# A change to a kernel

A Trainium2 kernel in raw Bass. Each change is traced through the code before it is run; then its result is given, and at the end why.

## The inputs

From the reference program:

~~~python
D_MODEL = 1024
BATCH = 1
SEQ = 256
DEPTH = 2
M_HEADS = 4
M_HEAD_DIM = 128
M_WIDTH = M_HEADS * M_HEAD_DIM
M_CONV = 4
M_CHUNK = 128
M_INIT = -1e30
ROPE_DIM = 64
ROPE_THETA = 10000.0
S_HEADS = 8
S_HEAD_DIM = ROPE_DIM
S_WIDTH = S_HEADS * S_HEAD_DIM
S_KV_RANK = 256
IDX_HEADS = 4
IDX_DIM = ROPE_DIM
IDX_TOPK_MAX = 256
S_QBLOCK = 64
DA_HEADS = 4
DA_HEAD_DIM = ROPE_DIM
DA_V_DIM = 2 * DA_HEAD_DIM
DA_WIDTH = DA_HEADS * DA_V_DIM
DA_QBLOCK = 128
N_BRANCH = 3
BRANCH_WIDTH = 512
FF_DIM = ((8 * D_MODEL + 3 * 256 - 1) // (3 * 256)) * 256
EPS = 1e-6
_SEG_SIZES = (
    2 * M_WIDTH,
    M_WIDTH,
    M_WIDTH,
    2 * M_HEADS,
    S_WIDTH,
    S_KV_RANK,
    IDX_HEADS * IDX_DIM,
    IDX_DIM,
    IDX_HEADS,
    2 * DA_HEADS * DA_HEAD_DIM,
    2 * DA_HEADS * DA_HEAD_DIM,
    DA_WIDTH,
    N_BRANCH * D_MODEL,
)
IN_COLS = sum(_SEG_SIZES)
RET_HEADS = 4
RET_QK_DIM = D_MODEL // RET_HEADS
RET_V_DIM = 2 * RET_QK_DIM
RET_V_TOTAL = RET_HEADS * RET_V_DIM
def setup_inputs(seed=0):
    out = dict(first_inputs(seed))
    for name, value in second_inputs(seed + 1).items():
        if name != "x":
            out[name + "_2"] = value
    return out
def setup_inputs(seed=0):
    import zlib
    import numpy as np
    out = dict(_drawn_inputs(seed))
    spreads = {}
    factors = {'b_gate': 2.691,
     'dsa_kv_norm_g': 3.349,
     'dsa_q_norm_g': 3.19,
     'dsa_k_norm_g': 8.0,
     'norm_ffn0_2': 3.4,
     'norm_final_2': 22.844,
     'norm_mix0_2': 4.488,
     'norm_mix1_2': 8.0,
     'norm_ffn1_2': 64.0}
    for name, (base, spread) in spreads.items():
        noise = np.random.default_rng([zlib.crc32(name.encode()), seed]).standard_normal(out[name].shape)
        drawn = base * np.exp(spread * noise) if base else spread * noise
        out[name] = __import__('jax').numpy.asarray(drawn.astype(out[name].dtype))
    for name, factor in factors.items():
        out[name] = (out[name] * factor).astype(out[name].dtype)
    return out
~~~

## The kernel

This version passes the check below. Parts that the changes do not touch are left out, as marked.

~~~python
import math
from contextlib import ExitStack
import numpy as np
import concourse.bass as bass
from concourse import mybir
F32 = mybir.dt.float32
F32R = mybir.dt.float32r
I32 = mybir.dt.int32
ALU = mybir.AluOpType
ACT = mybir.ActivationFunctionType
AX = mybir.AxisListType
P = 128
D = 1024
KT = D // P
SEQ = 256
TT = SEQ // P
DEPTH = 2
# ... lines 18 to 27 left out
C_QK, C_V, C_O, C_IF = 0, 1024, 1536, 2048
C_SQ, C_CKV, C_IQ, C_IK, C_IW, C_DQ, C_DK, C_DV, C_G = 2056, 2568, 2824, 3080, 3144, 3148, 3660, 4172, 4684
IN_COLS = 7756
FF1 = 2816
RH = 4
D_FF = 3584
NE = 8
UNIT = 2048
RING = 6
# ... lines 37 to 43 stand in the diff
PARAMS = 6
GROUPS = D_FF // HALF
EXPERT_SPLIT = NE * 6 * GROUPS
ZW = IN_COLS - C_O + 4
ZF = TT * ZW
# ... lines 49 to 62 left out
class Signal:
    def __init__(self, name, sem):
        self.name, self.sem = name, sem
        self.marked, self.seen = 0, {}
    def tick(self, n=1):
        self.marked += n
        return n
class Engine:
    def __init__(self, eng, name, points):
        self.eng, self.name = eng, name
        self.points, self.at_point = points, {}
    def next(self, sig, n=1):
        sig.seen[self.name] = sig.seen.get(self.name, 0) + n
        return sig.seen[self.name]
    def latest(self, sig):
        return sig.marked
    def point(self, name, sig):
        i = self.at_point[name, sig.name] = self.at_point.get((name, sig.name), -1) + 1
        return self.points[name][i][sig.name]
def build(nc, a, out, token_rows, expert_rows):
    ctx = ExitStack()
    with ctx:
        def sb(name, shape, dt=F32):
            return ctx.enter_context(nc.sbuf_tensor(name, shape, dt))
        def signal(name):
            return Signal(name, ctx.enter_context(nc.semaphore(name)))
# ... lines 89 to 95 left out
        x = sb("x_resid", [P, TT, D])
# ... lines 97 to 108 left out
        fin_g = ybuf[:, K2_COLS:K2_COLS + D]
# ... lines 110 to 133 left out
        with ExitStack() as room:
            oT_high = room.enter_context(nc.sbuf_tensor("oT_high", [P, 2 * KT, SEQ], F32R))
            xs_low = oT_high[:, 0:KT, :]
            xnT_low = oT_high[:, KT:2 * KT, :]
        xs = sb("xs", [P, TT, D])
        xnT = sb("xnT", [P, KT, SEQ])
# ... lines 140 to 156 left out
        with ExitStack() as ffns:
# ... lines 158 to 160 left out
            split = fx("split", [P, SPLITS, 2, UNIT])
# ... lines 162 to 184 left out
        at_gates = 4 * (C_G - C_O)
# ... lines 186 to 191 left out
        gates_high = [overlay("gates_high0", 4 * (C_IF - C_O), [P, UNIT], F32R),
                      overlay("gates_high1", at_tile + 4 * (C_IF - C_O), [P, UNIT], F32R),
                      overlay("gates_high2", at_heads + 4 * UNIT, [P, UNIT], F32R)]
        spare_high = [overlay(f"spare_high{i}", i * at_tile + at_gates + 4 * D, [P, UNIT], F32R) for i in range(TT)]
        gate_in_high = overlay("gate_in_high", at_heads, [P, KT, SEQ], F32R)
# ... lines 197 to 203 left out
        rk = xnT
# ... lines 205 to 207 left out
        ysb = xnT[:, :, :].rearrange("p (s k) t -> p s (k t)", s=2)
        R_LOGIT, R_RANK, R_M0, R_M1, R_TMP, R_MASK, R_GATE, R_SLOT = range(8)
        zeros = table2[:, 0:D]
        def gathered(c, tt):
            return table2[:, tt * D:(tt + 1) * D] if c else xs[:, tt, :]
# ... lines 213 to 223 left out
        for_act = signal("bank_for_act")
        for_dve = signal("bank_for_dve")
        act_freed = signal("act_emptied")
        dve_freed = signal("dve_emptied")
        high_act = signal("weights_high")
        half_high = signal("half_unit_high")
        half_low = signal("half_unit_low")
        low_made = signal("weights_low")
# ... lines 232 to 238 stand in the diff
        dve_step = signal("dve_step")
        setup_dve = signal("setup_by_dve")
        squares = signal("squares_summed")
        mean_sq = signal("mean_square")
        root = signal("root")
# ... lines 244 to 290 left out
        def place_split(m, shape):
            k, c = shape
            return [split[:, split_place(m), i, 0:k * c].rearrange("p (k c) -> p k c", k=k) for i in range(2)]
# ... lines 294 to 301 left out
                whole = [late_halves[h % HALVES][:, i * (UNIT // 2):(i + 1) * (UNIT // 2)] for i in range(2)]
            else:
                whole = [halves[:, half_place(h), i, :] for i in range(2)]
            return [w.rearrange("p (k c) -> p k c", k=KT) for w in whole] if by_column else whole
        def column_place(c):
# ... lines 307 to 317 stand in the diff
        z_v, z_o = (C_V, 512), (C_O, 512)
        z_if_sq, z_ckv, z_index, z_dq, z_dk, z_dv = [(C_IF + 440 * i, min(440, C_G - C_IF - 440 * i)) for i in range(6)]
        def score_bank(j):
            return (0, P, range(j, 8, 2)) if j < 2 else (1, SEQ, range(j // 4 * 4 + j % 2, j // 4 * 4 + 4, 2))
        groups1 = [(512 * i, 512) for i in range(5)] + [(2560, 256)]
# ... lines 323 to 335 left out
        def _(eng):
# ... lines 337 to 346 left out
            place_free = {}
# ... lines 348 to 371 left out
                    unit_read.append((half_low, h + 1))
                eng.wait_ge(half_low.sem, h + 1)
                return place_half(h, by_column)
            def take_column(shape):
# ... lines 376 to 383 stand in the diff
                eng.wait_ge(column_low.sem, c + 1)
                whole = (column_place(c)[:, 0:k * width], ring_low[:, n % RING, 0:k * width])
                return [v.rearrange("p (k c) -> p k c", k=k) for v in whole]
            def half_done(ins=None, sig=None):
                if ins is not None:
                    ins.then_inc(used.sem, used.tick())
                half_read.append((sig or used, (sig or used).marked))
# ... lines 391 to 393 left out
            def fill(pool):
                i = turn.get(pool, 0)
# ... lines 396 to 399 left out
            def hand(ins, b, who):
                sig, banks = (for_act, act_banks) if who == "act" else (for_dve, dve_banks)
                ins.then_inc(sig.sem, sig.tick())
                banks.append(b)
                last[b] = [(act_freed if who == "act" else dve_freed, sig.marked)]
# ... lines 405 to 407 left out
            def mm(o, l, r, first, final, **kw):
                return nc.tensor.matmul(o, l, r, start=first, stop=final, **kw)
            def point(name):
                points.setdefault(name, []).append(
                    {act_freed.name: for_act.marked, dve_freed.name: for_dve.marked})
            def read(ins, units):
                if ins is not None:
                    ins.then_inc(used.sem, used.tick())
                    unit_read.extend([(used, used.marked)] * units)
            def read_by(sig, units):
                unit_read.extend([(sig, sig.marked)] * units)
            def columns_done(sig, units):
                read_by(sig, units)
                column_read.extend([(sig, sig.marked)] * units)
            def split_done(sig, units):
                split_read.extend([(sig, sig.marked)] * units)
            def mm3(o, l, r, first, final):
                mm(o, l(0), r(0), first, False)
# ... lines 426 to 438 left out
            def norm_transposes(late=False, idle=(0, 0)):
# ... lines 440 to 444 left out
                for kp in range(4):
                    if late and kp % 2 == 0:
                        eng.wait_ge(dve_freed.sem, half_added[kp // 2])
# ... lines 448 to 450 left out
            def give_low(b):
                last[b].append((x_low, x_low.marked + x_low.tick()))
# ... lines 453 to 458 left out
            def input_split():
# ... lines 460 to 464 left out
                inputs_at[0] = x_low.marked - 3
            def turn_residual(h):
                eng.wait_ge(dve_freed.sem, half_added[h])
                turn_input(x, (2 * h, 2 * h + 1), HIGH if h else ALL)
                if h == 0:
                    inputs_at[0] = x_low.marked - 1
# ... lines 471 to 475 left out
            def feature_split(who):
# ... lines 477 to 486 left out
                half_done(sig=for_act if who == "act" else for_dve)
            def chunk_split(who):
# ... lines 489 to 498 left out
                half_done(sig=for_act)
            def to_x_split(lhs, ntile, ready, name="out"):
# ... lines 501 to 512 left out
                for h in range(2):
# ... lines 514 to 523 left out
                    half_added[h] = for_dve.marked
                half_done(sig=for_dve)
# ... lines 526 to 529 left out
            def xnT_wait():
                point("xnT")
                eng.wait_ge(act_freed.sem, pe.point("xnT", act_freed))
                eng.wait_ge(dve_freed.sem, pe.point("xnT", dve_freed))
            def xn_tile(k, tt):
                return xnT[:, k, tt * P:(tt + 1) * P]
            def chunk_tiles(n, bias=None):
                views = [take((4, n)), take((4, n))]
                for tt in range(TT):
                    b = fill(ALL)
                    if bias is not None:
                        mm(bank[b][:, 0:n], bias_row[:, bias:bias + 1].broadcast_to([P, P]), bias_parts[:, 0:n], True, False)
                    for k in range(KT):
                        ins = mm(bank[b][:, 0:n], xn_tile(k, tt), views[k // 4][:, k % 4, :],
                                 k == 0 and bias is None, k == KT - 1)
                    hand(ins, b, "act")
                    if tt == TT - 1:
                        read_by(for_act, 2)
                    yield
            def chunk(n):
                for _ in chunk_tiles(n):
# ... lines 551 to 553 left out
            def gate_part(i, k):
                return xnT_low[:, k, :] if i else gate_in_high[:, k, :]
            def split_chunk(n, part, bias=None):
                b = [fill(ALL) for _ in range(TT)]
                for u in range(2):
                    if bias is not None and u == 0:
                        for tt in range(TT):
                            mm(bank[b[tt]][:, 0:n], bias_row[:, bias:bias + 1].broadcast_to([P, P]), bias_parts[:, 0:n],
                               True, False)
                    w = take_column((4, n))
                    ins = []
                    for tt in range(TT):
                        c = slice(tt * P, (tt + 1) * P)
                        for k in range(4 * u, 4 * u + 4):
                            ins.append(mm3(bank[b[tt]][:, 0:n], lambda i: part(i, k)[:, c], lambda i: w[i][:, k % 4, :],
                                           k == 0 and bias is None, k == KT - 1))
                    if u == 0:
                        ins[-1].then_inc(used.sem, used.tick())
                        columns_done(used, 1)
                    else:
                        hand(ins[3], b[0], "act")
                        hand(ins[7], b[1], "act")
                        columns_done(for_act, 1)
                    yield
            def split_feature_major(who):
# ... lines 579 to 587 left out
                columns_done(for_act, 2)
            def feature_major(who, tiles=4):
                views = [take((4, 512)), take((4, 512))]
                for fp in range(2):
                    b = fill(ALL)
                    for f in range(2):
                        for k in range(KT):
                            c = (2 * fp + f) * P
                            ins = mm(bank[b][:, f * SEQ:(f + 1) * SEQ], views[k // 4][:, k % 4, c:c + P],
                                     xnT[:, k, :], k == 0, k == KT - 1)
                    hand(ins, b, who)
                read_by(for_act if who == "act" else for_dve, 2)
# ... lines 600 to 606 left out
            def gate_or_up(n, who, big=None, between=None, after_unit=None):
                b = [fill(LOW), fill(LOW)]
                shape = (4, 512) if n == 512 else (8, 256)
                for first in range(0, KT, shape[0]):
                    w = take_split(shape)
                    def body(tt):
                        c = slice(tt * P, (tt + 1) * P)
                        ins = []
                        for k in range(first, first + shape[0]):
                            input_ready(k)
                            ins.append(mm3(bank[b[tt]][:, 0:n], lambda i: parts[:, i, k, c],
                                           lambda i: w[i][:, k - first, :], k == 0, k == KT - 1))
                        return ins
                    if big is not None and inputs_at[0]:
                        eng.wait_ge(x_low.sem, inputs_at[0] + (first + shape[0]) // 2 - 1)
                        if first + shape[0] == KT:
                            inputs_at[0] = 0
                    if between is not None and first == 0:
                        body(1)
                        between()
# ... lines 627 to 629 left out
                    if first + shape[0] < KT:
# ... lines 631 to 636 left out
                split_done(for_act if who == "act" else for_dve, 1)
                point("gate" if who == "act" else "up")
            def turn_hidden(n, big=None, pool=LOW):
                eng.wait_ge(dve_freed.sem, pe.point("up", dve_freed))
# ... lines 641 to 648 left out
                for tt in (1, 0):
                    last[b[tt]].append((hidden_low, hidden_low.marked + hidden_low.tick()))
                    low_banks.append(b[tt])
            def turn_first(n, big=None):
                turn_hidden(n, big, HIGH)
                hidden_at[0] = hidden_low.marked
            def down_split(n, first, ends, big=None, units=(0, 1)):
                eng.wait_ge(hidden_low.sem, hidden_at[0])
                for u in units[:n // 256]:
                    w = take_split((2, 1024))
                    def body(tt):
                        c = slice(tt * P, (tt + 1) * P)
                        return [mm3(bank[4 + 2 * tt + h][:, :], lambda i: hidden(i, ends)[:, f, c],
                                    lambda i: w[i][:, f % 2, h * HALF:(h + 1) * HALF],
                                    first and f == 0, ends and f == n // P - 1)
# ... lines 664 to 668 left out
                if ends and n // 256 - 1 in units:
# ... lines 670 to 674 left out
                    split_done(for_dve if big is None else for_act, 1)
            def before_last(n, n_last, big=None):
# ... lines 677 to 679 left out
                hidden_at[0] = hidden_low.marked
            def ffn(groups):
                for i, (_, n) in enumerate(groups):
                    if i > 1:
                        turn_hidden(groups[i - 1][1])
                        hidden_at[0] = hidden_low.marked
                    gate_or_up(n, "act", between=None if i else lambda: turn_residual(1),
# ... lines 687 to 702 left out
            def layer(li):
# ... lines 704 to 709 left out
                def columns(z_chunk, name=None, split=False):
                    if split:
                        for _ in split_chunk(z_chunk[1], mix_part):
                            pass
                    else:
                        chunk(z_chunk[1])
                    if name:
                        point(name)
# ... lines 718 to 724 stand in the diff
                        pass
                columns(z_ckv, "ckv", True)
                columns(z_index, "index", True)
                eng.wait_ge(kvn_dve.sem, pe.next(kvn_dve))
                transposes(lambda i: yb[:, i % 2, (i // 2) * P:(i // 2 + 1) * P], 4, "dve")
                point("ckvT")
                columns(z_if_sq, "sq", True)
                eng.wait_ge(dve_freed.sem, pe.point("ckvT", dve_freed))
# ... lines 733 to 740 left out
                read_by(for_act, 1)
# ... lines 742 to 780 left out
                def turn_branch(parts=False):
                    for half in range(2):
                        transposes(lambda i: yb[:, i % 2, (2 * half + i // 2) * P:(2 * half + i // 2 + 1) * P], 4,
                                   "act")
                        if parts:
                            point("branch part")
                            give_low(last_bank[0])
                    point("branch")
# ... lines 789 to 791 left out
                def branch(br):
                    eng.wait_ge(act_freed.sem, pe.point("branch", act_freed))
                    views = [take((2, 1024)), take((2, 1024))]
                    for h in range(2):
                        for tt in range(TT):
                            if br == 2 and (h, tt) == (1, 1):
                                turn_merged(0)
                            b = fill(ALL)
                            for k in range(4):
                                ins = mm(bank[b][:, :], yT[:, br, k, tt * P:(tt + 1) * P],
                                         views[k // 2][:, k % 2, h * HALF:(h + 1) * HALF], k == 0, k == 3)
                            hand(ins, b, "dve")
                    read_by(for_dve, 2)
                def split_branch():
                    eng.wait_ge(act_freed.sem, pe.point("branch", act_freed))
                    eng.wait_ge(x_low.sem, x_low.marked)
                    w = [take_column((2, 1024)) for _ in range(2)]
                    for h in range(2):
                        for tt in range(TT):
                            b = fill(ALL)
                            for k in range(4):
                                ins = mm3(bank[b][:, :], lambda i: y1_part[i][:, k, tt * P:(tt + 1) * P],
# ... lines 814 to 819 stand in the diff
                head_scores(0)
                columns(z_dk, "dk")
                columns(z_dv, "dv")
                def turn_probs(j):
                    eng.wait_ge(prob_act.sem, 12 * li + j + 1)
                    transposes(lambda i: pbuf[:, j, i * P:(i + 1) * P], 4, "act")
# ... lines 826 to 841 stand in the diff
                    for i, h in enumerate(hs):
                        for s in range(tt + 1):
                            c = (i * (tt + 1) + s) * P
                            ins = mm(bank[bo][:, h * HD:(h + 1) * HD], pT[:, j % 2, c:c + P],
# ... lines 846 to 865 stand in the diff
                steps = [(0, 0), (1, 0), (1, 1)]
                def turn_diff(tt, jj):
                    eng.wait_ge(diff_dve.sem, pe.next(diff_dve))
                    transposes(lambda i: pbuf[:, 2 * (tt + jj), i * P:(i + 1) * P], 4, "act")
                    point("pT")
                turn_diff(*steps[0])
                next(between)
                next(between, None)
                half_free.append((for_act, for_act.marked))
                eng.wait_ge(act_freed.sem, pe.point("dv", act_freed))
# ... lines 876 to 888 left out
                branch(0)
                half_free.append((for_dve, for_dve.marked))
                eng.wait_ge(yb_dve.sem, pe.next(yb_dve))
                turn_branch()
                branch(2)
                half_free.append((mrg_dve, 2 * li + 2))
                merged_at = x_low.marked - 1
                def merged_ready(k):
                    if k == 1:
                        turn_merged(1)
                        half_free.append((for_act, for_act.marked))
# ... lines 900 to 925 left out
            def mlstm_values():
                eng.wait_ge(act_freed.sem, pe.point("v", act_freed))
                for h in range(4):
                    eng.wait_ge(dve_freed.sem, pe.point("weights", dve_freed))
# ... lines 930 to 956 left out
            for h in range(RH):
                eng.wait_ge(dve_freed.sem, pe.point("ret_w", dve_freed))
# ... lines 959 to 976 left out
            o_at = x_low.marked - 2 * (RH - 1) + 1
# ... lines 978 to 1014 left out
            eng.wait_ge(dve_freed.sem, pe.point("slots", dve_freed))
# ... lines 1016 to 1062 left out
            def combine(big, ends=False):
# ... lines 1064 to 1070 left out
                with eng.If(big):
                    for out in outs:
                        product(1, out, first=True, final=False)
                        product(0, out, first=False, final=True).then_inc(for_dve.sem, 1)
                with eng.Else():
                    for out in outs:
                        hand(product(0, out, first=True, final=True), out[0], "dve")
# ... lines 1078 to 1083 left out
            inputs_at[0] = x_low.marked - 3
            for e in range(NE):
                for i in range(GROUPS):
# ... lines 1087 to 1093 left out
                    elif i:
                        down_split(HALF, i == 1, False, big)
                        turn_hidden(HALF, big)
                        hidden_at[0] = hidden_low.marked
# ... lines 1098 to 1109 left out
                if e + 1 < NE:
                    inputs_at[0] = x_low.marked - 3
            combine(big_before, True)
        @block.scalar
        def _(eng):
# ... lines 1115 to 1119 left out
            def take():
                eng.wait_ge(for_act.sem, act.next(for_act))
# ... lines 1122 to 1140 left out
            def square(order):
                for tt, h in order:
                    if points_x[0]:
                        eng.wait_ge(dve_freed.sem, act.point("x", dve_freed))
# ... lines 1145 to 1172 left out
            def column_highs(count):
                for _ in range(count):
                    c = nth_column[0]
                    nth_column[0] += 1
                    n, size = unit_of_column[c]
                    eng.wait_ge(loaded[n % RING].sem, 16 * (n // RING + 1))
                    for sig, value in column_free[c]:
                        eng.wait_ge(sig.sem, value)
                    A(column_place(c)[:, 0:size], ring[:, n % RING, 0:size],
                      ACT.Copy).then_inc(column_high.sem, column_high.tick())
# ... lines 1183 to 1185 left out
            def norm(gain, evacuate=None, order=BY_TILE):
# ... lines 1187 to 1189 left out
                if evacuate is None:
                    evac_features(gain, xnT, (0, 2))
# ... lines 1192 to 1194 left out
            def expert_high(units, first=dense_splits):
                for _ in range(units):
# ... lines 1197 to 1199 left out
                    if m - SPLITS >= first:
                        sig, value = split_read[m - SPLITS]
                        eng.wait_ge(sig.sem, value)
                    A(split[:, split_place(m), 0, :], ring[:, n % RING, :],
# ... lines 1204 to 1213 left out
            def ffn_act(groups, gain, first):
# ... lines 1215 to 1217 left out
                def highs_to(count):
                    count = first + min(count, total)
                    expert_high(max(0, count - nth_split[0]), first)
# ... lines 1221 to 1235 left out
                assert nth_split[0] == first + total
# ... lines 1237 to 1263 left out
            def layer(li):
                norm(G_MIX + 8 * li, order=BY_TILE[2:] + BY_TILE[:2] if li else BY_TILE)
                eng.wait_ge(act_freed.sem, act.point("xnT", act_freed))
                eng.wait_ge(dve_freed.sem, act.point("xnT", dve_freed))
                for i in range(2):
                    A(mix_high[i][:, :, :], xnT[:, 4 * i:4 * i + 4, :], ACT.Copy).then_inc(mix_high_made.sem, mix_high_made.tick())
                column_highs(2)
                for c in range(4):
                    copy(cpad[:, 2 * c:2 * c + 2, 3:SEQ + 3], view=lambda b: b[:, :].rearrange("p (f t) -> p f t", f=2))
                    if c in (1, 3):
                        column_highs(2)
                def z_evac(col, n, func=ACT.Copy):
                    for tt in range(TT):
                        b = take()
# ... lines 1278 to 1284 stand in the diff
                    roots(o, i)
                def turned_heads(first):
                    for w in (first, first + 1):
                        for half in range(2):
                            copy(hT4[:, w, 2 * half:2 * half + 2, :].rearrange("p f t -> p (f t)"))
                def exps(highs_at=None):
                    for j in range(6):
                        if j == highs_at:
                            column_highs(1)
                        tt, ns, hs = score_bank(j)
                        eng.wait_ge(score_dve.sem, act.next(score_dve))
                        for i, h in enumerate(hs):
                            h += 8 * tt
                            s = pbuf[:, j, i * ns:(i + 1) * ns]
                            ins = A(s, s, ACT.Exp, bias=nmax[:, h:h + 1], accum_out=psum_row[:, 0, h:h + 1])
                        ins.then_inc(prob_act.sem, prob_act.tick())
                z_evac(*z_ckv)
                column_highs(2)
# ... lines 1303 to 1320 left out
                A(f, f, ACT.Ln, bias=1.0).then_inc(logf_act.sem, logf_act.tick())
                roots(hsum[:, 2, kB:kY], hsum[:, 1, kB:kY])
                for tt in range(TT):
                    copy(v_ext[:, tt, :, 0:M_DH], view=lambda b: b[:, :].rearrange("p (h d) -> p h d", h=4))
                z_evac(*z_o, ACT.Sigmoid)
                turned_heads(0)
                z_evac(*z_dq)
                exps()
# ... lines 1329 to 1352 stand in the diff
                    eng.wait_ge(dve_freed.sem, act.point("exponents", dve_freed))
# ... lines 1354 to 1365 stand in the diff
                column_highs(1)
                def last_gates(tts, i):
                    for tt in tts:
                        b = take()
                        A(zc(tt, gate_column(2) + i * HALF, HALF), b[:, :],
# ... lines 1371 to 1437 left out
            first = layer_splits * DEPTH
            expert_high(1, first)
# ... lines 1440 to 1442 left out
            expert_high(1, first)
            ffn_act(groups2, G_FFN0, first)
# ... lines 1445 to 1450 left out
            for c in range(4):
                half_highs(2)
                eng.wait_ge(dve_freed.sem, act.point("conv2 B", dve_freed))
# ... lines 1454 to 1462 left out
            evac_features(G_FFN1, xnT, (0, 2))
# ... lines 1464 to 1475 left out
        def _(eng):
# ... lines 1477 to 1479 left out
            def take():
                eng.wait_ge(for_dve.sem, dve.next(for_dve))
# ... lines 1482 to 1486 left out
            def emptied(ins):
                ins.then_inc(dve_freed.sem, dve_freed.tick())
                eng.wait_ge(dve_freed.sem, dve.latest(dve_freed))
# ... lines 1490 to 1496 left out
            def norm_inverse():
                eng.wait_ge(squares.sem, dve.next(squares))
                then(V.tensor_tensor(xsum[:, 0, :], xhalf[:, 0, :], xhalf[:, 1, :], ALU.add))
                mean_squares(xsum[:, 1, :], xsum[:, 0, :], D)
# ... lines 1501 to 1503 left out
            def evac_features(gain):
                for kp in (1, 3):
                    b = take()
                    for j in range(2):
                        k = 2 * kp + j
                        o, i = xnT[:, k, :], b[:, j * SEQ:(j + 1) * SEQ]
# ... lines 1510 to 1513 left out
                    ins.then_inc(dve_freed.sem, dve_freed.tick())
# ... lines 1515 to 1521 left out
            def lows(gain, dst=parts, pairs=range(4)):
                for kp in pairs:
# ... lines 1524 to 1526 left out
                    for j in range(2):
                        k = 2 * kp + j
                        ins = V.scalar_tensor_tensor(dst[:, 1, k, :], b[:, j * SEQ:(j + 1) * SEQ],
                                                     gcol[:, gain + k:gain + k + 1], dst[:, 0, k, :].bitcast(F32),
                                                     ALU.mult, ALU.subtract)
                    ins.then_inc(x_low.sem, 1)
            def weights_low(units):
                for _ in range(units):
# ... lines 1535 to 1537 left out
                    V.tensor_tensor(split[:, split_place(m), 1, :], ring[:, n % RING, :],
                                    split[:, split_place(m), 0, :].bitcast(F32),
                                    ALU.subtract).then_inc(low_made.sem, low_made.tick())
            nth_half = [0]
            def half_lows(count):
                for _ in range(count):
# ... lines 1544 to 1548 left out
                    V.tensor_tensor(low, half_of(n, j, by_column), high.bitcast(F32),
                                    ALU.subtract).then_inc(half_low.sem, half_low.tick())
# ... lines 1551 to 1554 left out
            def turned_low(kp):
# ... lines 1556 to 1559 left out
                V.tensor_tensor(low, b[:, :], high.bitcast(F32), ALU.subtract).then_inc(x_low.sem, 1)
            def add_to_x(order=BY_TILE):
                for tt, h in order:
# ... lines 1563 to 1565 left out
                    ins.then_inc(dve_freed.sem, dve_freed.tick())
                eng.wait_ge(dve_freed.sem, dve.latest(dve_freed))
# ... lines 1568 to 1572 left out
            def hidden_product(n, normed=True):
                eng.wait_ge(act_freed.sem, dve.point("gate", act_freed))
                for tt in (1, 0):
# ... lines 1576 to 1581 left out
                    ins.then_inc(dve_freed.sem, dve_freed.tick())
            def hidden_lows(n, late):
                eng.wait_ge(act_freed.sem, dve.point("turned", act_freed))
                for tt in (1, 0):
# ... lines 1586 to 1588 left out
                    V.tensor_tensor(low, b[:, 0:n].rearrange("p (f t) -> p f t", t=P), high.bitcast(F32),
                                    ALU.subtract).then_inc(hidden_low.sem, 1)
# ... lines 1591 to 1658 left out
            def setup():
# ... lines 1660 to 1675 left out
                V.tensor_tensor(low, bstage[32:32 + DEPTH * 6, :], low.bitcast(F32),
                                ALU.subtract).then_inc(bias_made.sem, bias_made.tick())
                eng.wait_ge(lam_act.sem, dve.next(lam_act))
                for li in range(DEPTH):
                    lam_init = 0.8 - 0.6 * math.exp(-0.3 * li)
                    then(V.tensor_tensor(lam[:, 2, li:li + 1], lam[:, 1, 2 * li + 1:2 * li + 2], lam[:, 1, 2 * li:2 * li + 1],
                                         ALU.subtract))
                    then(V.tensor_scalar(lam[:, 3, li:li + 1], lam[:, 2, li:li + 1], lam_init, None, ALU.subtract))
# ... lines 1684 to 1694 left out
            def mlstm_scans():
# ... lines 1696 to 1698 left out
                then(V.scalar_tensor_tensor(f, f, 0.0, rowf[:, ROW_LOG, :], ALU.min, ALU.subtract))
                then(V.tensor_tensor_scan(total, one, f, 0.0, ALU.mult, ALU.add))
                then(V.tensor_tensor(key, i, total, ALU.subtract))
                then(V.tensor_tensor_scan(cm, one, key, NEG, ALU.mult, ALU.max))
                then(V.scalar_tensor_tensor(rowf[:, ROW_FLOOR, :], total, -1.0, cm, ALU.mult, ALU.subtract))
# ... lines 1704 to 1706 left out
            def column_lows(count):
                for _ in range(count):
                    c = nth_column[0]
                    nth_column[0] += 1
                    n, size = unit_of_column[c]
                    eng.wait_ge(column_high.sem, c + 1)
                    V.tensor_tensor(ring_low[:, n % RING, 0:size], ring[:, n % RING, 0:size],
                                    column_place(c)[:, 0:size].bitcast(F32),
                                    ALU.subtract).then_inc(column_low.sem, column_low.tick())
            def mix_lows():
                for i in range(2):
                    eng.wait_ge(mix_high_made.sem, dve.next(mix_high_made))
                    V.tensor_tensor(xs_low[:, 4 * i:4 * i + 4, :], xnT[:, 4 * i:4 * i + 4, :], mix_high[i][:, :, :].bitcast(F32),
                                    ALU.subtract)
            def convolve(li):
                for f in range(KT):
                    if f == 4:
                        column_lows(2)
                    if f == 6:
                        column_lows(2)
# ... lines 1727 to 1746 left out
            def mlstm_weights():
                b = take()
                V.tensor_copy(floor[:, 0:5:4, :],
                              b[:, 0:16].rearrange("p (a c) -> p a c", a=2)).then_inc(dve_freed.sem, dve_freed.tick())
                for h in range(M_HEADS):
# ... lines 1752 to 1754 left out
                    ins.then_inc(dve_freed.sem, dve_freed.tick())
# ... lines 1756 to 1759 left out
                    ins.then_inc(dve_freed.sem, dve_freed.tick())
            def mlstm_values():
                eng.wait_ge(floor_act.sem, dve.next(floor_act))
                for h in range(M_HEADS):
# ... lines 1764 to 1768 left out
                    then(V.tensor_scalar(d, nd[:, :, 128], -1.0, None, ALU.mult))
                    then(V.tensor_tensor(d, nd[:, :, 128], d, ALU.max))
                    then(V.tensor_tensor(d, d, fl, ALU.max))
                    then(V.reciprocal(r, d))
                    for tt in range(TT):
# ... lines 1774 to 1779 stand in the diff
                    ins = V.tensor_tensor(yb[:, tt, :], yb[:, tt, :], zc(tt, C_O, HALF), ALU.mult)
                ins.then_inc(yb_dve.sem, yb_dve.tick())
            def top_keys():
                for tt in range(TT):
                    n, o = (P, 0) if tt == 0 else (SEQ, P)
# ... lines 1785 to 1807 left out
                    then(V.tensor_scalar(m, m, 1.0, -NEG, ALU.subtract, ALU.mult))
# ... lines 1809 to 1822 left out
            def layer(li):
# ... lines 1824 to 1828 left out
                column_lows(2)
# ... lines 1830 to 1840 left out
                def rope_from_z(col, i):
                    for tt in range(TT):
                        c = kA + 25 * tt + 8 * i
                        rope(zc(tt, col, 512), 8, tt, hsum[:, 3, c:c + 8], qk_gain[:, (0, 2, 3)[i], li, :],
                             done=rope_dve if tt else None)
# ... lines 1846 to 1853 left out
                column_lows(2)
# ... lines 1855 to 1860 left out
                ins.then_inc(dve_freed.sem, dve_freed.tick())
# ... lines 1862 to 1873 left out
                rope_from_z(C_SQ, 0)
# ... lines 1875 to 1886 left out
                eng.wait_ge(act_freed.sem, dve.point("dq", act_freed))
                z_sums(((1, (C_DQ, 8, HD)),))
                eng.wait_ge(act_freed.sem, dve.point("dk", act_freed))
                z_sums(((2, (C_DK, 8, HD)),))
# ... lines 1891 to 1907 stand in the diff
                    ins.then_inc(dve_freed.sem, dve_freed.tick())
                def merge(br, first):
                    eng.wait_ge(act_freed.sem, dve.point("gates", act_freed))
                    for h in range(2):
                        for tt in range(TT):
                            if br == 2 and (h, tt) == (1, 1):
# ... lines 1914 to 1916 left out
                            g = zc(tt, gate_column(br) + h * HALF, HALF)
                            m = xs[:, tt, h * HALF:(h + 1) * HALF]
                            if first:
                                emptied(V.tensor_tensor(m, b[:, :], g, ALU.mult))
                            else:
                                t = tmp[:, 2 * (tt % 2) + h, :]
                                emptied(V.tensor_tensor(t, b[:, :], g, ALU.mult))
                                ins = V.tensor_tensor(m, m, t, ALU.add)
                                if br == 0:
# ... lines 1926 to 1932 stand in the diff
                    b = bank[low_banks[nth_low[0]]]
# ... lines 1934 to 1946 stand in the diff
                for n in range(8):
                    tt, h = n // 4, n % 4
                    ns = SEQ if tt else P
                    j = 2 * (1 + h // 2) if tt else 0
# ... lines 1951 to 1958 left out
                    if n == 3:
                        column_lows(1)
                for tt in range(TT):
                    b = take()
                    V.tensor_copy(yb[:, tt, :], b[:, :]).then_inc(dve_freed.sem, dve_freed.tick())
                eng.wait_ge(dve_freed.sem, dve.latest(dve_freed))
# ... lines 1965 to 1989 left out
            for i in range(8):
# ... lines 1991 to 2001 left out
                V.tensor_tensor(o[:, f, :], u[0], u[1], ALU.subtract)
# ... lines 2003 to 2006 left out
            for h in range(RH):
# ... lines 2008 to 2010 left out
                ins.then_inc(dve_freed.sem, dve_freed.tick())
# ... lines 2012 to 2022 left out
            def o_lows(h):
                for fp in (2 * h, 2 * h + 1):
# ... lines 2025 to 2028 left out
                    V.tensor_tensor(oT_low[:, f, :].rearrange("p f t -> p (f t)"), b[:, :],
                                    oT_high[:, f, :].rearrange("p f t -> p (f t)").bitcast(F32),
                                    ALU.subtract).then_inc(x_low.sem, 1)
# ... lines 2032 to 2060 left out
            for c in range(4):
                pair = slice(2 * c, 2 * c + 2)
                b = take()
                V.tensor_tensor(cC[:, pair, :], b[:, :].rearrange("p (f t) -> p f t", f=2), cC[:, pair, :],
                                ALU.mult).then_inc(dve_freed.sem, dve_freed.tick())
                eng.wait_ge(dve_freed.sem, dve.latest(dve_freed))
                half_lows(2)
                eng.wait_ge(y_high.sem, c + 1)
                V.tensor_tensor(yparts[:, 1, pair, :], cC[:, pair, :], yparts[:, 0, pair, :].bitcast(F32),
                                ALU.subtract).then_inc(y_low.sem, y_low.tick())
# ... lines 2071 to 2100 left out
            then(V.tensor_tensor(rt2[:, 2, :], rt2[:, 1, :], rt2[:, 0, :], ALU.subtract))
# ... lines 2102 to 2140 left out
        def _(eng):
# ... lines 2142 to 2144 left out
            for _ in range(RH):
                eng.wait_ge(dve_freed.sem, pool.point("ret_w", dve_freed))
# ... lines 2147 to 2165 left out
        def _(eng):
# ... lines 2167 to 2170 left out
            def parameters():
# ... lines 2172 to 2177 left out
                assert params.marked == 16 * PARAMS
# ... lines 2179 to 2197 left out
            def rows_of(w, count, first=0):
                for r in range(first, first + count):
# ... lines 2200 to 2214 left out
            for li in range(DEPTH):
                w_in = a["w_in"][li]
                def gates(branch):
                    for i in range(2):
                        columns(w_in, C_G + (2 * branch + i) * HALF)
                def branch(br):
                    rows_of(a["w_branch"][li, br], 2)
# ... lines 2222 to 2230 left out
                gates(1)
                branch(1)
                gates(0)
                gates(2)
                branch(0)
                branch(2)
# ... lines 2237 to 2248 left out
            for col in (D, 2 * D, 0):
# ... lines 2250 to 2281 left out
    for tt in range(TT):
# ... lines 2283 to 2311 left out
def kernel(**inputs):
    import concourse.bacc as bacc
    from concourse.bass_utils import run_bass_kernel_spmd
# ... lines 2315 to 2324 left out
    w = arrays["moe_w_down_2"].reshape(NE, 2 * GROUPS, 2, P, D).transpose(0, 1, 3, 2, 4)
# ... lines 2326 to 2328 left out
    out = nc.dram_tensor("out", (1, SEQ, D), F32, kind="ExternalOutput").ap()
    token_rows = nc.dram_tensor("token_rows", (NE * SEQ, D), F32, kind="Internal").ap()
    expert_rows = nc.dram_tensor("expert_rows", ((NE - 1) * SEQ + 1, D), F32, kind="Internal").ap()
# ... lines 2332 to 2334 left out
~~~

## The check

Each version is built for the chip and then run in the instruction-level simulator with its race detector on. The run must end, and the outputs must be finite and agree with the reference within bounds. A version can fail by a data race, a semaphore race, a deadlock, NaN or inf, wrong values, a read of memory that it has not written, or a refusal by the build. The simulator fills memory that was never written with NaN and refuses most reads of bytes that still belong to an earlier tile.

## Change 1, to the kernel above

~~~diff
--- before.py
+++ after.py
@@ -37,7 +37,7 @@
 SPLITS = 4
 HALVES = 4
 LAYER_HALVES = DEPTH * KT
-LAYER_COLUMNS = 22
+LAYER_COLUMNS = 20
 RET_HALVES = 8 * 2 + 8 * 4 + 2 * KT
 OUT_HALVES = LAYER_HALVES + RET_HALVES + 12 * 2
 EARLY = 4
@@ -232,7 +232,6 @@
         column_high = signal("column_unit_high")
         column_low = signal("column_unit_low")
         mix_high_made = signal("mixer_inputs_high")
-        gate_in_low = signal("gate_inputs_low")
         x_low = signal("inputs_low")
         hidden_low = signal("hidden_low")
         act_step = signal("act_step")
@@ -307,11 +306,11 @@
             i = c % LAYER_COLUMNS
             if i < 8:
                 return columns_high[i % 4]
-            if i < 14:
+            if i < 12 or i in (14, 15):
                 return spare_high[i % 2]
-            return gates_high[2 if i == 20 else 0 if i == 21 else i % 2]
+            return gates_high[2 if i == 18 else 0 if i == 19 else i % 2]
         def gate_column(br):
-            return C_G + (1, 0, 2)[br] * D
+            return C_G + br // 2 * 2 * D
         def group_units(i, groups):
             up = (2 if groups[i][1] == HALF else 1) if i < len(groups) else 0
             return up, groups[i - 1][1] // 256 if i else 0
@@ -376,8 +375,8 @@
                 n, c = issued[0], len(unit_of_column)
                 issued[0] += 1
                 i = c % LAYER_COLUMNS
-                before = {8: [c - 1], 14: [], 15: [], 20: [], 21: [c - 3]}.get(
-                    i, [c - 4] if 4 <= i < 8 else [c - 2] if i > 8 else [])
+                before = {8: [c - 1], 10: [c - 2], 11: [c - 2], 19: [c - 3]}.get(
+                    i, [c - 4] if 4 <= i < 8 or 14 <= i < 18 else [])
                 column_free.append([column_read[j] for j in before] + place_free.pop(i, []))
                 k, width = shape
                 unit_of_column.append((n, k * width))
@@ -718,7 +717,8 @@
                 def gate_tiles(branch):
                     for i in range(2):
                         b = 6 * li + 2 * branch + i
-                        yield from split_chunk(512, gate_part, bias=b)
+                        yield from (chunk_tiles(512, bias=b) if (branch, i) == (1, 0) else
+                                    split_chunk(512, gate_part, bias=b))
                     point("gates")
                 def gates(branch):
                     for _ in gate_tiles(branch):
@@ -814,6 +814,7 @@
                                           lambda i: w[k // 2][i][:, k % 2, h * HALF:(h + 1) * HALF], k == 0, k == 3)
                             hand(ins, b, "dve")
                     columns_done(for_dve, 2)
+                    point("split branch")
                 columns(z_o, "o")
                 turn_heads(lambda tt, c: zc(tt, C_SQ + c, P), lambda tt, c: kv[:, tt, c:c + P])
                 columns(z_dq, "dq")
@@ -826,16 +827,14 @@
                     point("pT")
                 eng.wait_ge(bias_made.sem, 1)
                 between = gate_tiles(1)
-                gates_ready = pe.next(gate_in_low)
+                next(between)
                 turn_probs(0)
                 for j in range(6):
                     tt, _, hs = score_bank(j)
                     if j < 5:
                         turn_probs(j + 1)
-                    if j == 2:
-                        eng.wait_ge(gate_in_low.sem, gates_ready)
-                    if j > 1:
-                        next(between)
+                    if j < 4:
+                        next(between, None)
                     if j in (0, 2):
                         bo = fill(ALL)
                     eng.wait_ge(act_freed.sem, pe.point("pT", act_freed))
@@ -846,20 +845,19 @@
                                      kv[:, s, HALF + h * HD:HALF + (h + 1) * HD], s == 0, s == tt)
                     if j in (1, 5):
                         hand(ins, bo, "dve")
-                next(between, None)
                 point("dsa")
                 mlstm_weights()
                 eng.wait_ge(dve_freed.sem, pe.point("dsa", dve_freed))
                 turn_branch(True)
                 turn_heads(lambda tt, c: zc(tt, C_DQ + c, P), lambda tt, c: zc(tt, C_DK + c, P))
-                place_free[14] = place_free[15] = [(for_act, for_act.marked)]
+                place_free[12] = place_free[13] = [(for_act, for_act.marked)]
                 split_branch()
                 mlstm_values()
                 gates(0)
                 eng.wait_ge(yb_dve.sem, pe.next(yb_dve))
                 turn_branch()
                 head_scores(2)
-                place_free[20] = [(for_dve, for_dve.marked)]
+                place_free[18] = [(for_dve, for_dve.marked)]
                 between = gate_tiles(2)
                 for _ in range(3):
                     next(between)
@@ -1278,7 +1276,8 @@
                         A(zc(tt, col, n), b[:, 0:n], func).then_inc(act_freed.sem, act_freed.tick())
                 def gates(branch):
                     for i in range(2):
-                        column_highs(2)
+                        if i == 1:
+                            column_highs(2)
                         z_evac(gate_column(branch) + i * HALF, HALF, ACT.Sigmoid)
                 def head_roots(lo, hi):
                     o, i = (hsum[:, r, kA:kB].rearrange("p (t c) -> p t c", t=TT)[:, :, lo:hi] for r in (2, 1))
@@ -1329,24 +1328,24 @@
                 A(gate_in_high[:, :, :], xnT[:, :, :], ACT.Copy).then_inc(mix_high_made.sem, mix_high_made.tick())
                 z_evac(*z_dk)
                 head_roots(8, 24)
-                column_highs(2)
                 z_evac(*z_dv)
                 tile = iter([(0, 0), (1, 0), (0, 1), (1, 1)])
                 def gate_tile():
                     tt, i = next(tile)
                     b = take()
                     A(zc(tt, gate_column(1) + i * HALF, HALF), b[:, :], ACT.Sigmoid).then_inc(act_freed.sem, act_freed.tick())
+                gate_tile()
                 for j in range(6):
                     copy(pT[:, j % 2, :])
+                    if j == 1:
+                        column_highs(2)
+                        gate_tile()
+                    if j == 2:
+                        column_highs(1)
                     if j == 3:
-                        column_highs(1)
-                    if j == 4:
                         gate_tile()
                         gate_tile()
                         column_highs(1)
-                gate_tile()
-                gate_tile()
-                column_highs(1)
                 eng.wait_ge(dve_freed.sem, act.point("floor", dve_freed))
                 A(floor[:, 1, :], floor[:, 0, :], ACT.Exp).then_inc(floor_act.sem, floor_act.tick())
                 for h in range(M_HEADS):
@@ -1354,12 +1353,12 @@
                     for s, c in enumerate((slice(0, SEQ), slice(SEQ, 384))):
                         ins = A(pbuf[:, h, c], pbuf[:, h, c], ACT.Exp, bias=floor[:, 4, 4 * s + h:4 * s + h + 1])
                     ins.then_inc(decay_act.sem, decay_act.tick())
-                column_highs(1)
                 for half in range(2):
                     copy(y1_part[0][:, 2 * half:2 * half + 2, :].rearrange("p f t -> p (f t)"))
                 turned_heads(2)
-                column_highs(2)
+                column_highs(4)
                 roots(hsum[:, 2, kY:kY + 8], hsum[:, 1, kY:kY + 8])
+                eng.wait_ge(dve_freed.sem, act.point("split branch", dve_freed))
                 gates(0)
                 evac_features(G_MN + 4 * li, yT[:, 0, :, :], (0, 1))
                 exps(highs_at=3)
@@ -1774,6 +1773,7 @@
                         ins = V.tensor_scalar(yb[:, tt, h * P:(h + 1) * P], nd[:, tt, 0:128], r[:, tt:tt + 1], None,
                                               ALU.mult)
                     emptied(ins)
+                column_lows(2)
                 then(out_norm())
                 eng.wait_ge(act_freed.sem, dve.point("o", act_freed))
                 for tt in range(TT):
@@ -1891,17 +1891,15 @@
                 mean_squares(z_heads(1, 8, 24), z_heads(0, 8, 24), HD)
                 z_inverse(8, 24)
                 rope_from_z(C_DQ, 1)
-                column_lows(1)
+                rope_from_z(C_DK, 2)
                 eng.wait_ge(mix_high_made.sem, dve.next(mix_high_made))
-                eng.wait_ge(act_freed.sem, dve.point("dv", act_freed))
-                V.tensor_tensor(xnT_low, xnT[:, :, :], gate_in_high[:, :, :].bitcast(F32),
-                                ALU.subtract).then_inc(gate_in_low.sem, gate_in_low.tick())
-                column_lows(1)
-                rope_from_z(C_DK, 2)
+                V.tensor_tensor(xnT_low, xnT[:, :, :], gate_in_high[:, :, :].bitcast(F32), ALU.subtract)
                 column_lows(2)
                 eng.wait_ge(prob_act.sem, 12 * li + 6)
                 then(V.reciprocal(psum_row[:, 1, :], psum_row[:, 0, :]))
                 for tt in range(TT):
+                    if tt == 1:
+                        column_lows(2)
                     b = take()
                     ins = V.tensor_tensor(heads(yb[:, tt, :], 8), heads(b[:, :], 8), bc(psum_row[:, 1, 8 * tt:8 * tt + 8], HD),
                                           ALU.mult)
@@ -1926,7 +1924,6 @@
                                     then(ins)
                                 elif tt == TT - 1:
                                     ins.then_inc(mrg_dve.sem, mrg_dve.tick())
-                column_lows(1)
                 mlstm_weights()
                 for half in range(2):
                     eng.wait_ge(act_freed.sem, dve.point("branch part", act_freed))
@@ -1934,13 +1931,13 @@
                     nth_low[0] += 1
                     high, low = (y[:, 2 * half:2 * half + 2, :].rearrange("p f t -> p (f t)") for y in y1_part)
                     V.tensor_tensor(low, b[:, :], high.bitcast(F32), ALU.subtract).then_inc(x_low.sem, 1)
-                column_lows(2)
+                column_lows(1)
                 merge(1, True)
                 column_lows(1)
                 mlstm_values()
-                column_lows(3)
+                column_lows(2)
                 scores(lambda tt: const[:, K_DIAG:K_DIAG + P] if tt == 0 else causal2)
-                column_lows(2)
+                column_lows(1)
                 eng.wait_ge(prob_act.sem, 12 * li + 12)
                 then(V.reciprocal(psum_row[:, 1, :], psum_row[:, 0, :]))
                 then(V.tensor_scalar(psum_row[:, 2, :], psum_row[:, 1, :], lam[:, 3, li:li + 1], None, ALU.mult))
~~~

### Trace

1. The hunks in diff order.
- `LAYER_COLUMNS` goes from 22 to 20.
- The signal `gate_in_low` is removed.
- `column_place`: units 8 to 11 and 14, 15 go to `spare_high`, unit 18 to `gates_high[2]`, unit 19 to `gates_high[0]`, and 12, 13, 16, 17 to `gates_high[i % 2]`.
- `gate_column`: branches 0 and 1 share slot 0, and branch 2 takes slot 2.
- `take_column`: a new `before` table.
- `gate_tiles`: chunk (1, 0) becomes `chunk_tiles`, a plain matmul on `xnT`.
- `split_branch`: a new point "split branch".
- PE attention loop: one `next(between)` comes first, then `next(between, None)` for j < 4, and the `gate_in_low` wait is gone. `place_free` keys become 12, 13 and 18.
- ACT: `column_highs` and `gate_tile` are redistributed, and a `dve_freed` wait precedes `gates(0)`.
- DVE: `column_lows` is redistributed. The write of `xnT_low` loses both its wait on "dv" and its increment, and now follows `rope_from_z(C_DK, 2)`.

2. Unit counts. On ACT, `layer` prints 2+2+2+2 = 8 before the gates. After that come 2 (j=1), 1 (j=2), 1 (j=3), 4, 2 (`gates(0)`, i=1), 1 (`exps`) and 1, which is 12. The total is 20. On DVE, the 8 early units are followed by 2, 2, 1, 1, 2 (`mlstm_values`), 2, 1 and 1 (n == 3), again 12. The same sums on the old text give 22, so the numbering is units 8, 9 for gates(1) chunk 1, 10, 11 for the split branch, 12 to 15 for gates(0), and 16 to 19 for gates(2).

3. Is any reused place overwritten early?
- Units 10 and 11 wait for 8 and 9 (`c - 2`).
- Units 14 and 15 wait for 10 and 11 (`c - 4`).
- Units 16 and 17 wait for 12 and 13.
- Unit 19 waits for 16 (`c - 3`), which used `gates_high[0]`.
- Units 12, 13 and 18 use `place_free`.
- Unit 9 has an empty list, but unit 8 on the same ACT queue has already waited for unit 7, which is what the old entry for 9 named.

These indices all exist in `column_read` when they are taken.

4. ACT and PE hand order. PE hands gate(0,0), p0, p1, gate(1,0), p2 and p3. Then come both split gate banks, p4 and p5. The generator has four yields, and the fifth `next`, at j=3, runs `point("gates")`. ACT takes gate, copy 0, copy 1, gate, copy 2, copy 3, gate, gate, copy 4, copy 5. The two orders agree, and the tile iterator (0,0), (1,0), (0,1), (1,1) matches them.

5. Can this stretch deadlock? ACT at j=2 wants unit 10, so it waits for PE's `used` after unit 8 is read. PE reads unit 8 at j=1 once DVE has made its low part, and ACT made high 8 at j=1. ACT at j=3 wants unit 11, which needs unit 9's reader, and those matmuls are handed at j=2. `column_highs(4)` wants 14 after the split branch's `for_dve` hands. PE needs units 10 and 11 for those, and DVE makes them at `tt == 1`. Units 10 to 15 occupy six ring slots, equal to `RING`. No cycle shows.

6. Gate slot 0 is shared. ACT's `gates(0)` overwrites what `merge(1, True)` reads. The new point is recorded after the four `hand(ins, b, "dve")` calls, and `emptied(V.tensor_tensor(m, b[:, :], g, ALU.mult))` increments `dve_freed` once per bank after the gate has been read. `act.point("split branch", dve_freed)` therefore orders the overwrite.

7. Where does `xnT_low` live? `oT_high` is [P, 16, 256] of 4 bytes, 16384 bytes per partition, opened in `room`. That stack closes before `xs = sb("xs", [P, TT, D])` (8192 bytes) and `xnT = sb("xnT", [P, KT, SEQ])` (8192 bytes) are allocated. The halves are `xs_low = oT_high[:, 0:KT, :]` and `xnT_low = oT_high[:, KT:2 * KT, :]`. With the freed room reused in order, `xs_low` lies on `xs` and `xnT_low` on `xnT`. The names say this, and so does `mix_lows`, which puts its result in `xs_low` while `xnT` must survive for dq, dk and dv.

8. So `V.tensor_tensor(xnT_low, xnT[:, :, :], gate_in_high..., ALU.subtract)` replaces `xnT` in place by its residual. Every plain reader of `xnT` must be finished first. Formerly the last plain reader in the layer was `columns(z_dv, "dv")`, and the removed `eng.wait_ge(act_freed.sem, dve.point("dv", act_freed))` covered it: ACT emptied those banks only after the PE completed them.

9. The readers now are `columns(z_dv, "dv")` and the new `chunk_tiles(512, bias=b)`, whose matmuls use `xn_tile(k, tt)`, which is `xnT[:, k, tt * P:(tt + 1) * P]`. The gate chunk is issued by `next(between)` for tile 0 and by the j=0 `next` for tile 1, both after dv on the PE queue.

10. Does some other wait on DVE order this? The DVE waits visible ahead of the write are the "dq" and "dk" points, whatever `z_inverse(8, 24)` needs from ACT's `head_roots(8, 24)`, and `mix_high_made`. ACT copies `gate_in_high` before `z_evac(*z_dk)` and runs `head_roots(8, 24)` before `z_evac(*z_dv)`. Every one of those can be satisfied while the PE is still in dv. None counts dv or a gate tile. `column_lows(2)` comes after the write, and its `column_high` wait cannot protect an earlier instruction. Parts of `rope` are left out, but no printed wait names the later PE work.

11. Could PE be held until the write and so avoid a race? `take` of plain units waits only for loads. PE waits for `column_low` of unit 8 at j=1, after both plain tiles have been issued. That orders the split chunk's read of `xnT_low` after the write: DVE is a strict FIFO according to the Trainium skill's queue-depth notes, and `mix_lows` relies on the same shape. It does nothing for the plain reads, which are the wrong side of the hazard.

12. Weighing. The numbering, hand order, slot reuse and shared gate slot all hold. The in-place write to `xnT` by VectorE has no order against the PE's reads of the same SBUF bytes in dv and in the first gate chunk of branch 1. Wrong values could follow where DVE gets ahead, but the unordered accesses exist on every schedule, already in layer 0. The expected first failure is a data race report on `xnT`/`xnT_low`.

Verdict before the run: it fails with a data race (chance of passing: 4 in 100).

### Result

The version read memory that it had not written, or went out of bounds.

~~~text
RuntimeError: Attempt to read data for sbuf tensor xnT (id: 44) accessed memory that's potentially conflicting with
  - oT_high (line 135, 
~~~

## Trying a fix

Steps 8 to 10 found it: `xnT_low` is the upper half of `oT_high`, on `xnT`. The PE's late plain read of `xnT` meets bytes VectorE just wrote through `oT_high`. The message is cut after `line 135`. VectorE must wait for both plain gate tiles, which also covers dv.

~~~diff
--- before.py
+++ after.py
@@ -836,4 +836,6 @@
                     if j < 4:
                         next(between, None)
+                    if j == 0:
+                        point("plain gate")
                     if j in (0, 2):
                         bo = fill(ALL)
@@ -1894,4 +1896,5 @@
                 rope_from_z(C_DK, 2)
                 eng.wait_ge(mix_high_made.sem, dve.next(mix_high_made))
+                eng.wait_ge(act_freed.sem, dve.point("plain gate", act_freed))
                 V.tensor_tensor(xnT_low, xnT[:, :, :], gate_in_high[:, :, :].bitcast(F32), ALU.subtract)
                 column_lows(2)
~~~

ScalarE's increment for the second plain tile follows its matmuls, and dv's, so the overwrite comes last. The new risk is a deadlock. ScalarE reaches that tile after `pT` copies 0 and 1 and highs 8 and 9, which need only older reads and loads; the PE hands it before filling `bo` or waiting for unit 8's low part. No cycle shows. A slip in the renumbered columns or left-out bank bookkeeping could still surface. Chance of passing: 86 in 100.

The patched version passed the check.

The run confirms that the write of `xnT_low` now follows the plain reads, and that the simulator finds no deadlock; the patched version was not run on a chip. The patch cures the fault and keeps the rest of the change. It adds one wait: VectorE's residual, and the low parts of units 8 and 9 queued behind it, now wait until ScalarE has emptied the second plain gate tile.

## Why change 1 failed

The rule comes from the check's statement that the simulator refuses most reads of bytes that still belong to an earlier tile. The printed message names the two tensors, not whether dv or a plain gate tile made the refused read; the added wait covers both. Before the change, the VectorE wait on `dve.point("dv", act_freed)` covered the last plain reader. A chip could be harmed too: the Trainium skill's architecture page says engines synchronize only through semaphores, so the PE could multiply by residuals (not run).

The trace in hindsight. Steps 7 to 11 reached the real cause. Step 12 went wrong in saying "The expected first failure is a data race report on `xnT`/`xnT_low`". The check also names a refusal of a read of an earlier tile's bytes, and step 7 had already put two differently named tensors on one address. In most cases a write through one name followed by a read through the other meets that refusal.

Step 11 leans on "DVE is a strict FIFO" to order the split chunk's read of `xnT_low` behind a later `column_low` increment. The patched version keeps that order, without an increment on the write itself, and passed. That shows that the simulator accepts it; FIFO alone describes the queue, and the run says nothing of a chip. The 12 late units, the total of 20 and the hand order hold.

To carry over. When a change adds a reader of a buffer that is later overwritten through an aliased tensor, or drops a wait ahead of that overwrite, check that the overwrite is ordered after the last reader, by a wait on it or through a chain of waits. If the two names are different tensors, weigh the simulator's refusal of another tile's bytes ahead of a race report.
